# A change to a kernel

A Trainium2 kernel in Tile. Each change is traced through the code before it is run; then its result is given, and at the end why.

## The inputs

From the reference program:

~~~python
D_MODEL = 2048
BATCH = 1
SEQ = 256
DEPTH = 2
N_EVEN = (DEPTH + 1) // 2
N_ODD = DEPTH // 2
DN_ALPHA = (2.0 * DEPTH) ** 0.25
DN_BETA = (8.0 * DEPTH) ** -0.25
LN_EPS = 1e-5
CS_BLOCK = 128
POOL_WIDTH = D_MODEL // 2
POOL_WINDOWS = (2, 4, 8, 16)
POOL_GROUPS = len(POOL_WINDOWS)
POOL_GROUP_DIM = POOL_WIDTH // POOL_GROUPS
SB_HEADS = 8
SB_HEAD_DIM = (D_MODEL - POOL_WIDTH) // SB_HEADS
SB_WIDTH = SB_HEADS * SB_HEAD_DIM
SB_BLOCK = 128
EVEN_IN = POOL_WIDTH + 3 * SB_WIDTH
EVEN_MIX = POOL_WIDTH + SB_WIDTH
SGU_WIDTH = D_MODEL
SGU_GROUPS = 8
SGU_GROUP_DIM = SGU_WIDTH // SGU_GROUPS
SGU_CHUNK = 128
ODD_IN = 2 * SGU_WIDTH
FFN_DIM = 5632
N_EXPERTS = 8
TOP_K = 2
EXPERT_DIM = 1408
kernel_name = 'hybrid_pool_stickbreak_sgu_moe_deepnorm'
_first_inputs = setup_inputs
_narrow_inputs = setup_inputs
~~~

The reference program's inputs, by name, type and shape:

~~~text
x: float32 [1, 256, 2048]
even_w_in: float32 [1, 2048, 4096]
even_pool_w: float32 [1, 4, 256, 256]
even_pool_scale: float32 [1, 1024]
even_w_out: float32 [1, 2048, 2048]
even_ln1_g: float32 [1, 2048]
even_ln1_b: float32 [1, 2048]
even_ffn_w_gu: float32 [1, 2048, 11264]
even_ffn_w_down: float32 [1, 5632, 2048]
even_ln2_g: float32 [1, 2048]
even_ln2_b: float32 [1, 2048]
odd_w_in: float32 [1, 2048, 4096]
odd_sgu_ln_g: float32 [1, 2048]
odd_sgu_ln_b: float32 [1, 2048]
odd_sgu_w: float32 [1, 8, 128, 128]
odd_sgu_b: float32 [1, 8, 128]
odd_w_out: float32 [1, 2048, 2048]
odd_ln1_g: float32 [1, 2048]
odd_ln1_b: float32 [1, 2048]
odd_router: float32 [1, 2048, 8]
odd_moe_w_gu: float32 [1, 8, 2048, 2816]
odd_moe_w_down: float32 [1, 8, 1408, 2048]
odd_ln2_g: float32 [1, 2048]
odd_ln2_b: float32 [1, 2048]
~~~

## The kernel

This version passes the check below.

~~~python
import math
from contextlib import ExitStack
import numpy as np
import concourse.bass as bass
import concourse.tile as tile
from concourse import mybir
F32 = mybir.dt.float32
F32R = mybir.dt.float32r
BF16 = mybir.dt.bfloat16
I32 = mybir.dt.int32
AF = mybir.ActivationFunctionType
ALU = mybir.AluOpType
AX = mybir.AxisListType
P = 128
D = 2048
KC = D // P
NT = 2
CB = 512
NCB = D // CB
WINDOWS = (2, 4, 8, 16)
NEXP = 8
FF_BLOCKS = 5632 // CB
EXP_W = (512, 512, 384)
EXP_KC = 1408 // P
ALPHA = 4.0 ** 0.25
EPS = 1e-5
RSQRT_MAGIC = float(0x5F3759DF)
C_IDENT = 0
C_LT = 128
C_ONE = 256
C_IOTA1 = 384
C_IOTA8 = 512
C_MAIN = 520
C_NSUF = C_MAIN
C_NONE = C_NSUF + 128
C_NEG = C_NONE + 128
C_BAND = C_NEG + 128
C_ALL = C_BAND + 4 * 384
def make_consts():
    c = np.zeros((P, C_ALL), np.float32)
    i = np.arange(P)
    c[:, C_IDENT:C_IDENT + P] = np.eye(P)
    c[:, C_NSUF:C_NSUF + P] = np.where(i[:, None] >= i[None, :], -1.0, 0.0)
    c[:, C_NONE:C_NONE + P] = -1.0
    c[:, C_NEG:C_NEG + P] = np.where(i[:, None] >= i[None, :], -1e30, 0.0)
    c[:, C_LT:C_LT + P] = i[:, None] < i[None, :]
    c[:, C_ONE:C_ONE + P] = 1.0
    c[:, C_IOTA1:C_IOTA1 + P] = i[None, :] + 1
    c[:, C_IOTA8:C_IOTA8 + NEXP] = np.arange(NEXP)[None, :] - NEXP
    pos = np.arange(2 * P)
    for g, w in enumerate(WINDOWS):
        cnt = np.minimum(pos + 1, w).astype(np.float32)
        s, t = pos[:, None], pos[None, :]
        m = np.where((s <= t) & (s > t - w), np.float32(1.0) / cnt[None, :], np.float32(0.0))
        m = (m - np.eye(2 * P, dtype=np.float32)).astype(np.float32)
        o = C_BAND + g * 384
        c[:, o:o + 256] = m[:P]
        c[:, o + 256:o + 384] = m[P:, P:]
    return c
class Trunk:
    def __init__(self, ctx, tc, i, out):
        self.ctx, self.tc, self.nc, self.i, self.out = ctx, tc, tc.nc, i, out
    def pool(self, name, bufs=1, side=None, space=None):
        kw = {} if space is None else {"space": space}
        return self.tc.tile_pool(name=name, bufs=bufs, side=side, **kw)
    def acc(self):
        return self.pacc.tile([P, CB], F32, tag="acc", name="acc")
    def ps(self):
        return self.pps.tile([P, CB], F32, tag="ps", name="ps")
    def unit(self, name, dt=F32R, shape=None):
        return self.punit.tile(shape or [P, 8, P], dt, tag="unit", name=name)
    def after(self, ins, fence):
        if fence is not None:
            self.tc.add_manual_dep(ins.ins, fence.ins.name, mybir.DependencyInfo(
                mybir.DependencyClass.NoSync, mybir.DependencyReason.DATA), reason="order")
    def load_raw(self, src, kc, w, parts=1, tiles=None):
        src = src.rearrange("p (k n) -> p k n", k=kc)
        if tiles is None:
            raw = self.praw.tile([P, kc, w], F32, tag="raw", name="raw")
            tiles = [raw[:, q:q + kc // parts, :] for q in range(0, kc, kc // parts)]
        step = kc // len(tiles)
        for q, r in enumerate(tiles):
            self.nc.sync.dma_start(r, src[:, q * step:(q + 1) * step, :])
        return tiles
    def split(self, tiles, kc, w):
        nc = self.nc
        fence = self.fences.pop(0) if self.fences else None
        wh = self.pw.tile([P, kc, w], F32R, tag="wh", name="wh")
        wl = self.pw.tile([P, kc, w], F32R, tag="wl", name="wl")
        step = kc // len(tiles)
        for q, raw in enumerate(tiles):
            qs = slice(q * step, (q + 1) * step)
            self.after(nc.scalar.copy(wh[:, qs, :], raw), fence)
            self.after(nc.vector.tensor_tensor(wl[:, qs, :], raw, wh[:, qs, :].bitcast(F32), ALU.subtract), fence)
        return wh, wl
    def load_split(self, src, kc, w, parts=1):
        return self.split(self.load_raw(src, kc, w, parts), kc, w)
    def mm3(self, acc, xh, xl, wh, wl, first, last):
        mm = self.nc.tensor.matmul
        mm(acc, xh, wh, start=first, stop=False)
        mm(acc, xh, wl, start=False, stop=False)
        mm(acc, xl, wh, start=False, stop=last)
    def blocks(self, groups, lhs, tiles, w=CB):
        accs = {t: self.acc() for t in tiles}
        n = sum(g[2] for g in groups)
        k0 = 0
        for wh, wl, kc in groups:
            for t in tiles:
                for j in range(kc):
                    k = k0 + j
                    xh, xl = lhs(k, t)
                    self.mm3(accs[t][:, :w], xh, xl, wh[:, j, :], wl[:, j, :], k == 0, k == n - 1)
            k0 += kc
        return accs
    def block(self, groups, lhs, t, w=CB):
        return self.blocks(groups, lhs, [t], w)[t]
    def split_evac(self, src, hi, lo):
        self.nc.scalar.copy(hi, src)
        return self.nc.vector.tensor_tensor(lo, src, hi.bitcast(F32), ALU.subtract)
    def transpose4(self, src, n=4):
        ps = self.ps()
        for j in range(n):
            self.nc.tensor.transpose(ps[:, j * P:(j + 1) * P], src[:, j * P:(j + 1) * P], self.ident)
        return ps
    def load_gb(self, g, b):
        res = []
        for v in (g, b):
            cols = []
            for half in range(2):
                r = self.unit("gb", F32, [P, 1024])
                self.nc.sync.dma_start(r, v[half * 1024:(half + 1) * 1024].partition_broadcast(P))
                cols += [r[:, :CB], r[:, CB:]]
            res.append(cols)
        return res
    def stats_tile(self):
        return self.psm.tile([P, NCB, 6], F32, tag="stats", name="stats", bufs=4)
    def rstd(self, stats):
        nc, s = self.nc, self.psm
        mv = s.tile([P, 2], F32, tag="mv", name="mv", bufs=4)
        nc.vector.bn_aggr(mv, stats)
        v = s.tile([P, 1], F32, tag="lnv", name="lnv", bufs=4)
        y = s.tile([P, 1], F32, tag="lny", name="lny", bufs=4)
        q = s.tile([P, 1], F32, tag="lnq", name="lnq", bufs=4)
        nc.vector.tensor_scalar(v, mv[:, 1:2], EPS, None, ALU.add)
        nc.vector.tensor_scalar(y.bitcast(I32), v.bitcast(I32), -0.5, RSQRT_MAGIC, ALU.mult, ALU.add)
        for _ in range(3):
            nc.vector.scalar_tensor_tensor(q, y, v, y, ALU.mult, ALU.mult)
            nc.vector.tensor_scalar(q, q, -0.5, 1.5, ALU.mult, ALU.add)
            self.last = nc.vector.tensor_tensor(y, y, q, ALU.mult)
        return mv[:, 0:1], y
    def nmr(self, mean, rstd):
        r = self.psm.tile([P, 1], F32, tag="nmr", name="nmr", bufs=4)
        self.nc.vector.scalar_tensor_tensor(r, mean, -1.0, rstd, ALU.mult, ALU.mult)
        return r
    def ln_apply(self, x, mean, rstd, G, B, out=None):
        v = self.nc.vector
        v.scalar_tensor_tensor(x, x, mean, G, ALU.subtract, ALU.mult)
        v.scalar_tensor_tensor(x if out is None else out, x, rstd, B, ALU.mult, ALU.add)
    def add_stats(self, t, n, acc, stats, first):
        nc = self.nc
        hs = self.h[t][:, n * CB:(n + 1) * CB]
        if first:
            nc.vector.scalar_tensor_tensor(hs, hs, ALPHA, acc, ALU.mult, ALU.add)
        else:
            nc.vector.tensor_tensor(hs, hs, acc, ALU.add)
        if stats is not None:
            nc.vector.bn_stats(stats[:, n, :], hs)
    def ln_to_lhs(self, t, stats, which, xT):
        nc = self.nc
        mean, rstd = self.rstd(stats)
        self.fences += [self.last] * (1 if t == 0 else 7)
        gc, bc = self.lncols[:, 2 * which, :], self.lncols[:, 2 * which + 1, :]
        for half in range(2):
            xh = self.unit("xh")
            xl = self.unit("xl")
            for q in range(2):
                n = half * 2 + q
                hs = self.h[t][:, n * CB:(n + 1) * CB]
                nc.vector.tensor_scalar(hs, hs, mean, rstd, ALU.subtract, ALU.mult)
                ps = self.transpose4(hs).rearrange("p (c t) -> p c t", c=4)
                f = self.pln.tile([P, 4, P], F32, tag="lnT", name="lnT")
                for j in range(4):
                    c = n * 4 + j
                    nc.scalar.activation(f[:, j, :], ps[:, j, :], AF.Identity, bias=bc[:, c:c + 1],
                                         scale=gc[:, c:c + 1])
                self.split_evac(f, xh[:, q * 4:q * 4 + 4, :], xl[:, q * 4:q * 4 + 4, :])
            xT[t, half] = (xh, xl)
    def finish_h(self, G, B):
        v = self.nc.vector
        def piece(t, n, fence):
            hs = self.h[t][:, n * CB:(n + 1) * CB]
            self.after(v.tensor_tensor(hs, hs, G[n], ALU.mult), fence)
            v.tensor_tensor(hs, hs, B[n], ALU.add)
        self.todo = [(t, n, piece) for n in range(NCB) for t in range(NT)]
    def flush(self, fence, k=2):
        for _ in range(min(k, len(self.todo))):
            t, n, piece = self.todo.pop(0)
            piece(t, n, fence)
    @staticmethod
    def lhs_of(xT):
        def lhs(k, t):
            xh, xl = xT[t, k // 8]
            return xh[:, k % 8, :], xl[:, k % 8, :]
        return lhs
    def even_mixer(self):
        nc, i = self.nc, self.i
        xT = {}
        first = []
        def load_x(t, half):
            xh, xl = self.unit("x0h"), self.unit("x0l")
            raw = self.praw.tile([P, 8, P], F32, tag="raw", name="xraw")
            nc.sync.dma_start(raw, i["xT"][t, half].rearrange("p (k n) -> p k n", k=8))
            for q in range(2):
                qs = slice(q * 4, q * 4 + 4)
                self.split_evac(raw[:, qs, :], xh[:, qs, :], xl[:, qs, :])
            xT[t, half] = (xh, xl)
        for kg in range(4):
            if kg % 2 == 0:
                load_x(0, kg // 2)
            first.append((*self.load_split(i["even_w_in"][0, kg], 4, CB, parts=2 if kg == 0 else 1), 4))
            if kg % 2 == 0:
                load_x(1, kg // 2)
        self.load_consts()
        lhs = self.lhs_of(xT)
        with self.pool("att", side="right") as pa:
            self.pa = pa
            self.ca = pa.tile([P, C_ALL - C_MAIN], F32, tag="ca", name="ca", bufs=1)
            self.band = self.ca[:, C_BAND - C_MAIN:]
            self.nsuf = self.ca[:, 0:P]
            self.none = self.ca[:, P:2 * P]
            self.poolw = pa.tile([P, 4, 2, 256], F32, tag="poolw", name="poolw", bufs=1)
            self.pscale = pa.tile([P, 8], F32, tag="pscale", name="pscale", bufs=1)
            self.negm = pa.tile([P, P], BF16, tag="negm", name="negm", bufs=1)
            self.identb = pa.tile([P, P], BF16, tag="identb", name="identb", bufs=1)
            self.mixA = None
            self.mixP = None
            v = {}
            qk = {}
            for n in range(8):
                groups = first if n == 0 else [
                    (*self.load_split(i["even_w_in"][n, kg], 4, CB), 4) for kg in range(4)]
                if n == 2:
                    nc.sync.dma_start(self.ca, i["consts"][:, C_MAIN:C_ALL])
                    nc.vector.tensor_copy(self.negm, self.ca[:, 2 * P:3 * P])
                    nc.vector.tensor_copy(self.identb, self.ident)
                    nc.sync.dma_start(self.poolw, i["even_pool_w"].rearrange("p (g c d) -> p g c d", g=4, c=2))
                    nc.sync.dma_start(self.pscale, i["even_pool_scale"])
                if n == 0:
                    for t in range(NT):
                        v[t] = self.unit("v", F32, [P, 1024])
                if 2 <= n < 6:
                    qk[n] = self.unit("qkT", F32, [P, 4, 2 * P])
                if n == 6:
                    self.p = {}
                both = self.blocks(groups, lhs, range(NT)) if n == 0 else None
                for t in range(NT):
                    acc = both[t] if n == 0 else self.block(groups, lhs, t)
                    if n < 2:
                        nc.scalar.copy(v[t][:, n * CB:(n + 1) * CB], acc)
                    elif n < 6:
                        tok = pa.tile([P, CB], F32, tag="tok", name="tok", bufs=2)
                        nc.scalar.mul(tok, acc, 1.0 / math.sqrt(P) if n % 2 == 0 else 1.0)
                        ps = self.transpose4(tok).rearrange("p (c t) -> p c t", c=4)
                        nc.vector.tensor_copy(qk[n][:, :, t * P:(t + 1) * P], ps)
                    else:
                        p = pa.tile([P, CB], F32, tag="p", name="p", bufs=3)
                        nc.scalar.copy(p, acc)
                        self.p[t] = p
                        self.pool_mixer(n - 6, t)
                if n in (3, 5):
                    self.attention((n - 3) // 2, qk[n - 1], qk[n], v)
        mixA, mixP = self.mixA, self.mixP
        def mlhs(k, t):
            m = mixA if k < 8 else mixP
            return m[t][0][:, k % 8, :], m[t][1][:, k % 8, :]
        return mlhs
    def attention(self, half, qT, kT, v):
        nc, pa = self.nc, self.pa
        if self.mixA is None:
            self.mixA = {t: (self.unit("mAh"), self.unit("mAl")) for t in range(NT)}
        W = 3 * P
        for hl in range(4):
            head = half * 4 + hl
            Z = self.ps()
            mm = nc.tensor.matmul
            mm(Z[:, 0:256], kT[:, hl, 0:P], qT[:, hl, :], start=True, stop=False, skip_group_check=True)
            mm(Z[:, 256:W], kT[:, hl, P:], qT[:, hl, P:], start=False, stop=False, skip_group_check=True)
            mm(Z[:, 0:P], self.identb, self.negm, start=False, stop=False, skip_group_check=True)
            mm(Z[:, 256:W], self.identb, self.negm, start=False, stop=False, skip_group_check=True)
            L = pa.tile([P, W], F32, tag="attL", name="attL", bufs=2)
            nc.scalar.activation(L, Z[:, :W], AF.Abs)
            nc.scalar.activation(L, L, AF.Exp, scale=-1.0)
            nc.scalar.activation(L, L, AF.Ln, bias=1.0)
            nc.vector.scalar_tensor_tensor(L, Z[:, :W], 0.0, L, ALU.max, ALU.add)
            mm(Z[:, :W], self.nsuf, L, start=False, stop=False, skip_group_check=True)
            mm(Z[:, P:256], self.none, L[:, 256:W], start=False, stop=True, skip_group_check=True)
            a = pa.tile([P, W], F32, tag="atta", name="atta", bufs=2)
            nc.scalar.activation(a, Z[:, :W], AF.Exp)
            O = self.ps()
            hs = slice(head * P, (head + 1) * P)
            mm(O[:, 0:256], v[0][:, hs], a[:, 0:256], start=True, stop=False, skip_group_check=True)
            mm(O[:, P:256], v[1][:, hs], a[:, 256:W], start=False, stop=True, skip_group_check=True)
            for t in range(NT):
                hi, lo = self.mixA[t]
                self.split_evac(O[:, t * P:(t + 1) * P], hi[:, head, :], lo[:, head, :])
    def pool_mixer(self, n, t):
        nc, pa = self.nc, self.pa
        mm = nc.tensor.matmul
        if self.mixP is None:
            self.mixP = {}
        if t not in self.mixP:
            self.mixP[t] = (self.unit("mPh"), self.unit("mPl"))
        hi, lo = self.mixP[t]
        for gl in range(2):
            g = n * 2 + gl
            bo = g * 384
            ps = self.ps()
            for c in range(2):
                cs = slice(gl * 256 + c * P, gl * 256 + (c + 1) * P)
                o = ps[:, c * P:(c + 1) * P]
                if t == 0:
                    mm(o, self.p[0][:, cs], self.band[:, bo:bo + P], start=c == 0, stop=True, skip_group_check=True)
                else:
                    mm(o, self.p[0][:, cs], self.band[:, bo + P:bo + 256], start=c == 0, stop=False,
                       skip_group_check=True)
                    mm(o, self.p[1][:, cs], self.band[:, bo + 256:bo + 384], start=False, stop=True,
                       skip_group_check=True)
            dT = pa.tile([P, 2, P], F32, tag="dT", name="dT", bufs=2)
            nc.scalar.copy(dT, ps[:, 0:256].rearrange("p (c t) -> p c t", c=2))
            y = self.ps()
            for d in range(2):
                for c in range(2):
                    mm(y[:, d * P:(d + 1) * P], self.poolw[:, g, c, d * P:(d + 1) * P], dT[:, c, :],
                       start=d == 0 and c == 0, stop=c == 1, skip_group_check=True)
            for d in range(2):
                ch = g * 2 + d
                sc = self.pscale[:, ch:ch + 1]
                ys = y[:, d * P:(d + 1) * P]
                nc.scalar.mul(hi[:, ch, :], ys, sc)
                nc.vector.scalar_tensor_tensor(lo[:, ch, :], ys, sc, hi[:, ch, :].bitcast(F32),
                                               ALU.mult, ALU.subtract)
    def out_proj(self, w, lhs, g, b, router=None):
        stats = [self.stats_tile() for _ in range(NT)]
        for n in range(NCB):
            groups = [(*self.load_split(w[n, kg], 4, CB), 4) for kg in range(4)]
            if n == NCB - 1:
                G, B = self.load_gb(g, b)
                if router is not None:
                    self.load_ahead()
            for t in range(NT):
                acc = self.block(groups, lhs, t)
                self.add_stats(t, n, acc, stats[t], True)
                if router is not None:
                    if n > 0:
                        router(t, n - 1)
                    if n == NCB - 1:
                        router(t, n)
        return stats, G, B
    def ffn(self, xT, G, B):
        nc, i = self.nc, self.i
        lhs = self.lhs_of(xT)
        stats = [self.stats_tile() for _ in range(NT)]
        with self.pool("ffn", side="right") as pf:
            def gate_up(j):
                accs = {}
                hT = {}
                for u in range(2):
                    groups = [(*self.load_split(i["even_ffn_gu"][j, u, kg], 4, CB), 4) for kg in range(4)]
                    for t in range(NT):
                        accs[u, t] = self.block(groups, lhs, t)
                        if j == 1 or (j == 0 and u == 1):
                            self.flush(self.lo_ins)
                        if u == 1:
                            hT[t] = self.swiglu(pf, accs[0, t], accs[1, t], CB, 4, "f")
                return hT
            def down(j, hT, last):
                groups = [(*self.load_split(i["even_ffn_down"][j, n], 4, CB), 4) for n in range(NCB)]
                order = [(t, n) for t in range(NT) for n in range(NCB)] if last else \
                        [(t, n) for n in range(NCB) for t in range(NT)]
                G = B = None
                if last:
                    G, B = self.load_gb(i["even_ln2_g"], i["even_ln2_b"])
                for t, n in order:
                    acc = self.block([groups[n]], lambda k, t: (hT[t][0][:, k, :], hT[t][1][:, k, :]), t)
                    self.add_stats(t, n, acc, stats[t] if last else None, j == 0)
                return G, B
            prev = None
            self.finish_h(G, B)
            self.lo_ins = None
            for j in range(FF_BLOCKS):
                hT = gate_up(j)
                if prev is not None:
                    down(j - 1, prev, False)
                prev = hT
            G, B = down(FF_BLOCKS - 1, prev, True)
        return stats, G, B
    def swiglu(self, pf, gate, up, w, nch, tag):
        nc = self.nc
        s = self.pln.tile([P, CB], F32, tag="lnT", name="silu")
        nc.scalar.activation(s[:, :w], gate[:, :w], AF.Silu)
        nc.vector.tensor_tensor(s[:, :w], s[:, :w], up[:, :w], ALU.mult)
        ps = self.transpose4(s, nch)
        hi = pf.tile([P, 4, P], F32R, tag="hTh", name="hTh", bufs=4)
        lo = pf.tile([P, 4, P], F32R, tag="hTl", name="hTl", bufs=4)
        pv = ps[:, :w].rearrange("p (c t) -> p c t", c=nch)
        self.lo_ins = self.split_evac(pv, hi[:, :nch, :], lo[:, :nch, :])
        return hi, lo
    def sgu(self, xT, G0, B0):
        nc, i = self.nc, self.i
        lhs = self.lhs_of(xT)
        mix = {}
        with self.pool("sgu", side="right") as pg:
            wT = pg.tile([P, 8, P], F32, tag="sguw", name="sguw", bufs=1)
            bB = pg.tile([P, 8, P], F32, tag="sgub", name="sgub", bufs=1)
            v = {(t, hf): pg.tile([P, 1024], F32, tag="sguv", name="sguv", bufs=4)
                 for t in range(NT) for hf in range(2)}
            mT = {}
            self.finish_h(G0, B0)
            stats = [self.stats_tile() for _ in range(NT)]
            G = B = None
            for n in range(8):
                groups = [(*self.load_split(i["odd_w_in"][n, kg], 4, CB), 4) for kg in range(4)]
                if n == 1:
                    nc.sync.dma_start(wT, i["odd_sgu_w"].rearrange("p (g t) -> p g t", g=8))
                    nc.sync.dma_start(bB.rearrange("p g t -> p (g t)"), i["odd_sgu_b"].partition_broadcast(P))
                    nc.gpsimd.affine_select(wT, wT, pattern=[[0, 8], [1, P]], compare_op=ALU.is_ge, fill=0.0,
                                            base=0, channel_multiplier=-1)
                if n == 3:
                    G, B = self.load_gb(i["odd_sgu_ln_g"], i["odd_sgu_ln_b"])
                for t in range(NT):
                    acc = self.block(groups, lhs, t)
                    if n < 4:
                        vs = v[t, n // 2][:, (n % 2) * CB:(n % 2 + 1) * CB]
                        nc.scalar.activation(vs, acc, AF.Gelu_apprx_tanh)
                        bs = nc.vector.bn_stats(stats[t][:, n, :], vs)
                        if n in (1, 2):
                            self.flush(bs)
                        if n == 3:
                            mean, rstd = self.rstd(stats[t])
                            for q in range(4):
                                vs = v[t, q // 2][:, (q % 2) * CB:(q % 2 + 1) * CB]
                                self.ln_apply(vs, mean, rstd, G[q], B[q])
                                ps = self.ps()
                                for j in range(4):
                                    c = q * 4 + j
                                    nc.tensor.matmul(ps[:, j * P:(j + 1) * P],
                                                     v[t, q // 2][:, (c % 8) * P:(c % 8 + 1) * P],
                                                     wT[:, c // 2, :], start=True, stop=True)
                                if q % 2 == 0:
                                    mT[t, q // 2] = self.unit("mT", F32)
                                nc.vector.tensor_tensor(
                                    mT[t, q // 2][:, (q % 2) * 4:(q % 2) * 4 + 4, :].rearrange(
                                        "p (g c) t -> p g c t", c=2),
                                    ps.rearrange("p (g c t) -> p g c t", g=2, c=2),
                                    bB[:, q * 2:q * 2 + 2, :].unsqueeze(2).to_broadcast([P, 2, 2, P]),
                                    ALU.add)
                    else:
                        q = n - 4
                        u = pg.tile([P, CB], F32, tag="sguu", name="sguu", bufs=2)
                        nc.scalar.activation(u, acc, AF.Gelu_apprx_tanh)
                        ps = self.transpose4(u).rearrange("p (c t) -> p c t", c=4)
                        m = self.pln.tile([P, 4, P], F32, tag="lnT", name="sgum")
                        cs = slice((q % 2) * 4, (q % 2) * 4 + 4)
                        nc.vector.tensor_tensor(m, ps, mT[t, q // 2][:, cs, :], ALU.mult)
                        if q % 2 == 0:
                            mix[t, q // 2] = (self.unit("mxh"), self.unit("mxl"))
                        hi, lo = mix[t, q // 2]
                        self.split_evac(m, hi[:, cs, :], lo[:, cs, :])
        return self.lhs_of(mix)
    def router_prep(self, pm):
        nc, i = self.nc, self.i
        self.gR = pm.tile([P, KC, NEXP], F32, tag="gR", name="gR", bufs=1)
        bR = pm.tile([P, KC, NEXP], F32, tag="bR", name="bR", bufs=1)
        cols = pm.tile([P, 2, KC], F32, tag="rcols", name="rcols", bufs=1)
        red = pm.tile([P, 2 * NEXP], F32, tag="rred", name="rred", bufs=1)
        self.rows = pm.tile([P, 2 * NEXP], F32, tag="rrows", name="rrows", bufs=1)
        nc.sync.dma_start(bR, i["odd_router"].rearrange("p (k e) -> p k e", k=KC))
        nc.sync.dma_start(cols, i["ln_cols"][:, 4 * KC:].rearrange("p (a c) -> p a c", a=2))
        for a, dst in ((0, self.gR), (1, bR)):
            nc.vector.tensor_tensor(dst, bR, cols[:, a, :].unsqueeze(2).to_broadcast([P, KC, NEXP]), ALU.mult)
            nc.vector.tensor_reduce(red[:, a * NEXP:(a + 1) * NEXP], dst.rearrange("p k e -> p e k"), AX.X, ALU.add)
        ps = self.ps()
        nc.tensor.matmul(ps[:, :2 * NEXP], self.c[:, C_ONE:C_ONE + P], red, start=True, stop=True)
        nc.vector.tensor_copy(self.rows, ps[:, :2 * NEXP])
        self.lg = self.acc()
    def router_step(self, t, n):
        nc = self.nc
        ps = self.transpose4(self.h[t][:, n * CB:(n + 1) * CB])
        rT = self.pln.tile([P, CB], F32, tag="lnT", name="rT")
        nc.scalar.copy(rT, ps)
        for j in range(4):
            k = n * 4 + j
            nc.tensor.matmul(self.lg[:, t * NEXP:(t + 1) * NEXP], rT[:, j * P:(j + 1) * P], self.gR[:, k, :],
                             start=k == 0 and t == 0, stop=k == KC - 1, skip_group_check=True)
    def load_ahead(self):
        self.ahead = []
        for u in range(2):
            for kg in range(4):
                n = u * 4 + kg
                tiles = None
                if 4 <= n < 7:
                    tiles = [self.unit("ahead", F32, [P, 2, CB]) for _ in range(2)]
                elif n == 7:
                    tiles = [self.pm.tile([P, 4, P], F32, tag="hTh", name="ahead", bufs=4).rearrange(
                        "p a b -> p (a b)").unsqueeze(1) for _ in range(4)]
                self.ahead.append(self.load_raw(self.i["odd_moe_gu"][0, u, kg], 4, CB, tiles=tiles))
        tiles = [self.pm.tile([P, 4, P], F32, tag="hTl", name="ahead", bufs=4).rearrange(
            "p a b -> p (a b)").unsqueeze(1) for _ in range(4)]
        self.ahead.append(self.load_raw(self.i["odd_moe_gu"][0, 2, 0], 4, CB, tiles=tiles))
    def moe_raw(self, src, kc, w):
        self.turn += 1
        tiles = None
        if self.turn % 5 == 0 and kc == 4 and self.turn > 0:
            tiles = [self.unit("raw", F32, [P, 2, w]) for _ in range(2)]
        return self.load_raw(src, kc, w, tiles=tiles)
    def moe(self, pm, stats, G, B):
        self.turn = 0
        nc, tc, i = self.nc, self.tc, self.i
        xtok = {}
        sel, pos1, gg = {}, {}, {}
        mm = nc.tensor.matmul
        for t in range(NT):
            gg[t] = pm.tile([P, 2 * P], F32R, tag="gg", name="gg", bufs=2)
            nc.vector.tensor_copy(gg[t][:, :P], self.ident)
            nc.gpsimd.memset(gg[t][:, P:].bitcast(F32), 0.0)
        for t in range(NT):
            mean, rstd = self.rstd(stats[t])
            if t == 0:
                self.fences += [self.last]
            nmr = self.nmr(mean, rstd)
            lrow = pm.tile([P, NEXP], F32, tag="lrow", name="lrow", bufs=2)
            logits = pm.tile([P, NEXP], F32, tag="logits", name="logits", bufs=2)
            nc.vector.scalar_tensor_tensor(lrow, self.rows[:, :NEXP], nmr, self.rows[:, NEXP:],
                                           ALU.mult, ALU.add)
            nc.vector.scalar_tensor_tensor(logits, self.lg[:, t * NEXP:(t + 1) * NEXP], rstd, lrow,
                                           ALU.mult, ALU.add)
            sel[t], gates = self.top2(logits)
            if t == 1:
                self.fences += [self.last] * 3
            gv = gg[t][:, P:P + 2 * NEXP].rearrange("p (e s) -> p e s", s=2)
            nc.scalar.copy(gv[:, :, 0], gates)
            nc.vector.tensor_tensor(gv[:, :, 1], gates, gv[:, :, 0].bitcast(F32), ALU.subtract)
            pp = self.ps()
            mm(pp[:, :NEXP], self.c[:, C_LT:C_LT + P], sel[t], start=True, stop=t == 0)
            if t == 1:
                mm(pp[:, :NEXP], self.c[:, C_ONE:C_ONE + P], sel[0], start=False, stop=True)
            pos1[t] = pm.tile([P, NEXP], F32, tag="pos1", name="pos1", bufs=2)
            nc.vector.scalar_tensor_tensor(pos1[t], pp[:, :NEXP], 1.0, sel[t], ALU.add, ALU.mult)
            for half in range(2):
                xtok[t, half] = (self.unit("xth", shape=[P, 1024]), self.unit("xtl", shape=[P, 1024]))
            for n in range(NCB):
                hs = self.h[t][:, n * CB:(n + 1) * CB]
                if t:
                    nc.scalar.activation(hs, hs, AF.Identity, bias=nmr, scale=rstd)
                    nc.vector.tensor_tensor(hs, hs, G[n], ALU.mult)
                    nc.vector.tensor_tensor(hs, hs, B[n], ALU.add)
                else:
                    self.ln_apply(hs, mean, rstd, G[n], B[n])
                xh, xl = xtok[t, n // 2]
                cs = slice((n % 2) * CB, (n % 2 + 1) * CB)
                nc.scalar.copy(xh[:, cs], hs)
                nc.gpsimd.tensor_tensor(xl[:, cs], hs, xh[:, cs].bitcast(F32), ALU.subtract)
        cnt = self.ps()
        mm(cnt[:, :NEXP], self.c[:, C_ONE:C_ONE + P], sel[0], start=True, stop=False)
        mm(cnt[:, :NEXP], self.c[:, C_ONE:C_ONE + P], sel[1], start=False, stop=True)
        most = pm.tile([P, 1], I32, tag="most", name="most", bufs=1)
        nc.vector.tensor_reduce(most, cnt[:, :NEXP], AX.X, ALU.max)
        fstats = [self.stats_tile() for _ in range(NT)]
        gat = self.gather(xtok, [pos1[t][:, 0:2] for t in range(NT)], gg, 0, 0)
        for q in range(4):
            gat[3](q)
        for e in range(NEXP):
            cur = gat
            hT = self.expert_up(e, cur, e % 2)
            step = None
            if e % 2 and e + 1 < NEXP:
                gat = self.gather(xtok, [pos1[t][:, e + 1:e + 3] for t in range(NT)], gg, e + 1, 0)
                step = gat[3]
            self.expert_down(e, cur, e % 2, hT, e == 0, fstats if e == NEXP - 1 else None, step)
        G, B = self.load_gb(i["odd_ln2_g"], i["odd_ln2_b"])
        self.turn = -10000
        most_v = nc.values_load(most[0:1, 0:1], min_val=0, max_val=2 * P)
        with tc.If(most_v > P):
            pr = pm.tile([P, NT, NEXP], F32, tag="pr", name="pr", bufs=1)
            for t in range(NT):
                nc.vector.tensor_copy(pr[:, t, :], pos1[t])
            with tc.For_i(0, NEXP) as e:
                gat = self.gather(xtok, [pr[:, t, 0:1] for t in range(NT)], gg, 0, P, num=1)
                for q in range(4):
                    gat[3](q)
                hT = self.expert_up(e, gat, 0)
                self.expert_down(e, gat, 0, hT, False, None)
                sh = pm.tile([P, NT, 3 * NEXP], F32, tag="sh", name="sh", bufs=1)
                for t in range(NT):
                    gv = gg[t][:, P:P + 2 * NEXP]
                    nc.vector.tensor_copy(sh[:, t, :NEXP], pr[:, t, :])
                    nc.vector.tensor_copy(sh[:, t, NEXP:], gv.bitcast(F32))
                    nc.vector.tensor_copy(pr[:, t, 0:NEXP - 1], sh[:, t, 1:NEXP])
                    nc.vector.tensor_copy(gv[:, 0:2 * NEXP - 2], sh[:, t, NEXP + 2:3 * NEXP])
            for t in range(NT):
                for n in range(NCB):
                    nc.vector.bn_stats(fstats[t][:, n, :], self.h[t][:, n * CB:(n + 1) * CB])
        k = 0
        for t in range(NT):
            mean, rstd = self.rstd(fstats[t])
            nmr = self.nmr(mean, rstd)
            for n in range(NCB):
                hs = self.h[t][:, n * CB:(n + 1) * CB]
                if k % 3 == 2:
                    self.ln_apply(hs, mean, rstd, G[n], B[n])
                else:
                    nc.scalar.activation(hs, hs, AF.Identity, bias=nmr, scale=rstd)
                    nc.vector.tensor_tensor(hs, hs, G[n], ALU.mult)
                    nc.gpsimd.tensor_tensor(hs, hs, B[n], ALU.add)
                nc.sync.dma_start(self.out[t * P:(t + 1) * P, n * CB:(n + 1) * CB], hs)
                k += 1
    def top2(self, logits):
        nc, s = self.nc, self.pm
        vec = nc.vector
        def small(tag, w=NEXP):
            return s.tile([P, w], F32, tag=tag, name=tag, bufs=2)
        m8 = small("m8")
        vec.max(m8, logits)
        eq = small("eq")
        i8 = self.c[:, C_IOTA8:C_IOTA8 + NEXP]
        idx = small("idx", 1)
        ohs = []
        for r in range(2):
            if r == 0:
                vec.tensor_scalar(eq, logits, m8[:, 0:1], None, ALU.is_equal)
            else:
                vec.scalar_tensor_tensor(eq, logits, m8[:, 1:2], ohs[0], ALU.is_equal, ALU.is_gt)
            vec.tensor_tensor(eq, eq, i8, ALU.mult)
            vec.tensor_reduce(idx, eq, AX.X, ALU.min)
            oh = small(f"oh{r}")
            vec.tensor_scalar(oh, i8, idx, None, ALU.is_equal)
            ohs.append(oh)
        ex = small("ex", 1)
        w1 = small("w1", 1)
        w2 = small("w2", 1)
        vec.tensor_tensor(ex, m8[:, 1:2], m8[:, 0:1], ALU.subtract)
        nc.scalar.activation(ex, ex, AF.Exp)
        vec.tensor_scalar(w1, ex, 1.0, None, ALU.add)
        vec.reciprocal(w1, w1)
        vec.tensor_tensor(w2, ex, w1, ALU.mult)
        sel = small("sel")
        gates = small("gates")
        self.last = vec.tensor_tensor(sel, ohs[0], ohs[1], ALU.add)
        vec.tensor_scalar(gates, ohs[0], w1, None, ALU.mult)
        vec.scalar_tensor_tensor(gates, ohs[1], w2, gates, ALU.mult, ALU.add)
        return sel, gates
    def gather(self, xtok, pos, gg, e, offset, num=2):
        nc, pm = self.nc, self.pm
        mm = nc.tensor.matmul
        Dt = []
        for t in range(NT):
            d = pm.tile([P, 2, P], F32R, tag="Dt", name="Dt", bufs=2)[:, :num, :]
            for p in range(num):
                if offset:
                    nc.vector.tensor_scalar(d[:, p, :], self.iota1, float(offset), pos[t][:, p:p + 1],
                                            ALU.add, ALU.is_equal)
                else:
                    nc.vector.tensor_scalar(d[:, p, :], self.iota1, pos[t][:, p:p + 1], None, ALU.is_equal)
            Dt.append(d)
        xe = {}
        us = {}
        def quarter(q):
            for part in range(2):
                if q % (3 - num) == 0:
                    us[part] = self.unit("xe", shape=[P, (3 - num) * 4, num * P])
                u = us[part][:, q % (3 - num) * 4:q % (3 - num) * 4 + 4, :]
                for r in range(2):
                    ps = self.ps()
                    for j in range(2):
                        o = ps[:, j * num * P:(j + 1) * num * P]
                        c = q * 4 + r * 2 + j
                        cs = slice((c % 8) * P, (c % 8 + 1) * P)
                        for t in range(NT):
                            mm(o, xtok[t, c // 8][part][:, cs], Dt[t].rearrange("p a b -> p (a b)"),
                               start=j == 0 and t == 0, stop=t == 1, skip_group_check=True)
                    nc.scalar.copy(u[:, r * 2:r * 2 + 2, :],
                                   ps[:, :2 * num * P].rearrange("p (c t) -> p c t", c=2))
                xe[q, part] = u
        DTs, gss = [], []
        for p in range(num):
            ps = self.ps()
            for t in range(NT):
                mm(ps[:, t * 256:(t + 1) * 256], Dt[t][:, p, :], gg[t], start=t == 0, stop=True,
                   skip_group_check=True)
            DT = pm.tile([P, NT, P], F32R, tag="DT", name="DT", bufs=3)
            pv = ps.rearrange("p (a b) -> p a b", a=2)
            nc.scalar.copy(DT, pv[:, :, 0:P])
            gs = pm.tile([P, 1], F32, tag="gs", name="gs", bufs=4)
            nc.vector.tensor_reduce(gs, pv[:, :, P + 2 * (e + p):P + 2 * (e + p) + 2], AX.XY, ALU.add)
            DTs.append(DT)
            gss.append(gs)
        return xe, DTs, gss, quarter
    def expert_up(self, e, gat, p):
        i, pm = self.i, self.pm
        xe = gat[0]
        def lhs(k, t):
            ts = slice(p * P, (p + 1) * P)
            return xe[k // 4, 0][:, k % 4, ts], xe[k // 4, 1][:, k % 4, ts]
        hT = []
        for b, w in enumerate(EXP_W):
            accs = []
            for u in range(2):
                groups = []
                for kg in range(4):
                    if b < 2:
                        src = i["odd_moe_gu"][e, b * 2 + u, kg]
                    else:
                        src = i["odd_moe_gu2"][e, u, kg]
                    raw = self.ahead.pop(0) if self.ahead else self.moe_raw(src, 4, w)
                    groups.append((*self.split(raw, 4, w), 4))
                accs.append(self.block(groups, lhs, 0, w))
            hT.append(self.swiglu(pm, accs[0], accs[1], w, w // P, "m"))
        return hT
    def expert_down(self, e, gat, p, hT, first, stats, step=None):
        nc, i, pm = self.nc, self.i, self.pm
        DT, gs = gat[1][p], gat[2][p]
        def lhs(k, t):
            return hT[k // 4][0][:, k % 4, :], hT[k // 4][1][:, k % 4, :]
        for n in range(NCB):
            if step is not None:
                step(n)
            groups = []
            for kg, kc in enumerate((4, 4, 3)):
                o = kg * 4 * CB * P
                src = i["odd_moe_down"][e, n][o:o + kc * CB * P].rearrange("(p m) -> p m", p=P)
                groups.append((*self.split(self.moe_raw(src, kc, CB), kc, CB), kc))
            acc = self.block(groups, lhs, 0)
            yh = pm.tile([P, CB], F32R, tag="yh", name="yh", bufs=2)
            yl = pm.tile([P, CB], F32R, tag="yl", name="yl", bufs=1)
            nc.scalar.mul(yh, acc, gs)
            nc.vector.scalar_tensor_tensor(yl, acc, gs, yh.bitcast(F32), ALU.mult, ALU.subtract)
            for t in range(NT):
                ps = self.ps()
                nc.tensor.matmul(ps, DT[:, t, :], yh, start=True, stop=False)
                nc.tensor.matmul(ps, DT[:, t, :], yl, start=False, stop=True)
                self.add_stats(t, n, ps, None if stats is None else stats[t], first)
    def load_consts(self):
        nc, i = self.nc, self.i
        nc.sync.dma_start(self.c, i["consts"][:, 0:C_MAIN])
        nc.sync.dma_start(self.lncols, i["ln_cols"][:, :4 * KC].rearrange("p (a c) -> p a c", a=4))
    def build(self):
        nc, ctx, i = self.nc, self.ctx, self.i
        e = ctx.enter_context
        pc = e(self.pool("const"))
        self.psm = e(self.pool("small"))
        self.pln = e(self.pool("ln", 2))
        self.praw = e(self.pool("raw", 4))
        self.pw = e(self.pool("w", 4))
        self.punit = e(self.pool("units", 18))
        self.pacc = e(self.pool("acc", 4, space=bass.MemoryType.PSUM))
        self.pps = e(self.pool("ps", 4, space=bass.MemoryType.PSUM))
        self.c = pc.tile([P, C_MAIN], F32, tag="c", name="c")
        self.fences = []
        self.lncols = pc.tile([P, 4, KC], F32, tag="lncols", name="lncols")
        self.ident = self.c[:, C_IDENT:C_IDENT + P]
        self.iota1 = self.c[:, C_IOTA1:C_IOTA1 + P]
        nc.scalar.preload_act_table_set("natural_log_exp_and_others")
        mlhs = self.even_mixer()
        ph = e(self.pool("h", side="right"))
        self.h = [ph.tile([P, D], F32, tag=f"h{t}", name=f"h{t}") for t in range(NT)]
        for t in range(NT):
            nc.sync.dma_start(self.h[t], i["x"][t * P:(t + 1) * P, :])
        stats, G, B = self.out_proj(i["even_w_out"], mlhs, i["even_ln1_g"], i["even_ln1_b"])
        xT = {}
        for t in range(NT):
            self.ln_to_lhs(t, stats[t], 0, xT)
        stats, G, B = self.ffn(xT, G, B)
        xT = {}
        for t in range(NT):
            self.ln_to_lhs(t, stats[t], 1, xT)
        mlhs = self.sgu(xT, G, B)
        pm = e(self.pool("moe", side="right"))
        self.pm = pm
        self.router_prep(pm)
        stats, G, B = self.out_proj(i["odd_w_out"], mlhs, i["odd_ln1_g"], i["odd_ln1_b"], self.router_step)
        self.moe(pm, stats, G, B)
def trunk_kernel(tc, i, out):
    with ExitStack() as ctx:
        Trunk(ctx, tc, i, out).build()
def pack_cols(w, cols, kgroups, width):
    kc = w.shape[0] // (P * kgroups)
    v = np.stack([w[:, c:c + width] for c in cols])
    v = v.reshape(len(cols), kgroups, kc, P, width)
    return np.ascontiguousarray(v.transpose(0, 1, 3, 2, 4)).reshape(len(cols), kgroups, P, kc * width)
def layouts(x, even_w_in, even_pool_w, even_pool_scale, even_w_out, even_ln1_g, even_ln1_b,
            even_ffn_w_gu, even_ffn_w_down, even_ln2_g, even_ln2_b,
            odd_w_in, odd_sgu_ln_g, odd_sgu_ln_b, odd_sgu_w, odd_sgu_b, odd_w_out,
            odd_ln1_g, odd_ln1_b, odd_router, odd_moe_w_gu, odd_moe_w_down,
            odd_ln2_g, odd_ln2_b):
    a = {}
    x2 = np.ascontiguousarray(x[0])
    a["x"] = x2
    a["xT"] = np.ascontiguousarray(
        x2.reshape(NT, P, 2, 8, P).transpose(0, 2, 4, 3, 1)).reshape(NT, 2, P, 8 * P)
    a["consts"] = make_consts()
    cols = [3072, 3584, 1024, 2048, 1536, 2560, 0, 512]
    a["even_w_in"] = pack_cols(even_w_in[0], cols, 4, CB)
    a["even_pool_w"] = np.ascontiguousarray(
        even_pool_w[0].reshape(4, 2, P, 256).transpose(2, 0, 1, 3)).reshape(P, 4 * 2 * 256)
    a["even_pool_scale"] = np.ascontiguousarray(even_pool_scale[0].reshape(8, P).T)
    wo = pack_cols(even_w_out[0], range(0, D, CB), 4, CB)
    a["even_w_out"] = np.ascontiguousarray(wo[:, [2, 3, 0, 1]])
    for n, v in (("even_ln1_g", even_ln1_g), ("even_ln1_b", even_ln1_b), ("even_ln2_g", even_ln2_g),
                 ("even_ln2_b", even_ln2_b), ("odd_ln1_g", odd_ln1_g), ("odd_ln1_b", odd_ln1_b),
                 ("odd_ln2_g", odd_ln2_g), ("odd_ln2_b", odd_ln2_b),
                 ("odd_sgu_ln_g", odd_sgu_ln_g), ("odd_sgu_ln_b", odd_sgu_ln_b)):
        a[n] = np.ascontiguousarray(v[0])
    ff = FF_BLOCKS * CB
    cols = [c for j in range(FF_BLOCKS) for c in (j * CB, ff + j * CB)]
    a["even_ffn_gu"] = pack_cols(even_ffn_w_gu[0], cols, 4, CB).reshape(FF_BLOCKS, 2, 4, P, 4 * CB)
    wd = even_ffn_w_down[0].reshape(FF_BLOCKS, 4, P, NCB, CB)
    a["even_ffn_down"] = np.ascontiguousarray(wd.transpose(0, 3, 2, 1, 4)).reshape(FF_BLOCKS, NCB, P, 4 * CB)
    a["odd_w_in"] = pack_cols(odd_w_in[0], [2048, 2560, 3072, 3584, 0, 512, 1024, 1536], 4, CB)
    a["ln_cols"] = np.ascontiguousarray(np.stack(
        [v[0].reshape(KC, P).T for v in (even_ln1_g, even_ln1_b, even_ln2_g, even_ln2_b, odd_ln1_g, odd_ln1_b)],
        axis=1)).reshape(P, 6 * KC)
    a["odd_sgu_w"] = np.ascontiguousarray(odd_sgu_w[0].transpose(2, 0, 1)).reshape(P, 8 * P)
    a["odd_sgu_b"] = np.ascontiguousarray(odd_sgu_b[0].reshape(8 * P))
    a["odd_w_out"] = pack_cols(odd_w_out[0], range(0, D, CB), 4, CB)
    a["odd_router"] = np.ascontiguousarray(
        odd_router[0].reshape(KC, P, NEXP).transpose(1, 0, 2)).reshape(P, KC * NEXP)
    ed = EXP_KC * P
    gu = odd_moe_w_gu[0]
    a["odd_moe_gu"] = np.stack([pack_cols(gu[x], [0, ed, CB, ed + CB], 4, CB) for x in range(NEXP)])
    a["odd_moe_gu2"] = np.stack([pack_cols(gu[x], [2 * CB, ed + 2 * CB], 4, EXP_W[2]) for x in range(NEXP)])
    wd = odd_moe_w_down[0].reshape(NEXP, EXP_KC, P, NCB, CB)
    a["odd_moe_down"] = np.concatenate(
        [np.ascontiguousarray(wd[:, k:k + kc].transpose(0, 3, 2, 1, 4)).reshape(NEXP, NCB, P * kc * CB)
         for k, kc in ((0, 4), (4, 4), (8, 3))], axis=2)
    return a
def build_nc(shapes):
    import concourse.bacc as bacc
    nc = bacc.Bacc("TRN2", target_bir_lowering=False, num_devices=1, dynamic_dma_scratch_size=1024)
    i = {n: nc.dram_tensor(f"in_{n}_dram", s, F32, kind="ExternalInput").ap() for n, s in shapes.items()}
    out = nc.dram_tensor("out_0_dram", (NT * P, D), F32, kind="ExternalOutput").ap()
    with tile.TileContext(nc) as tc:
        trunk_kernel(tc, i, out)
    return nc
def kernel(**inputs):
    from concourse.bass_utils import run_bass_kernel_spmd as run
    a = layouts(**{n: np.asarray(v) for n, v in inputs.items()})
    nc = build_nc({n: v.shape for n, v in a.items()})
    r = run(nc, [{f"in_{n}_dram": v for n, v in a.items()}], core_ids=[0])
    return r.results[0]["out_0_dram"].reshape(1, NT * P, D)
~~~

## The check

Each version is built for the chip and then run in the instruction-level simulator with its race detector on. The run must end, and the outputs must be finite and agree with the reference within bounds. A version can fail by a data race, a semaphore race, a deadlock, NaN or inf, wrong values, a read of memory that it has not written, or a refusal by the build. The simulator fills memory that was never written with NaN and refuses most reads of bytes that still belong to an earlier tile. Tile gives a tile its slot at its first write; tiles of one tag take their slots in the order in which the code first writes them, while other ready work may be reordered; a deadlock over slots is found when the kernel is built. The race detector takes semaphore waits and drains, with what follows from them, as order. Queue order serves between TensorE's matmuls and transposes, except in the row-tile case below; on another engine it does not order a compute instruction's write after an earlier compute instruction's read, whatever the distance. It also counts as data races, when nothing orders them, two engines on one PSUM bank and 32-partition quadrant, reads included; two matmuls from different row tiles of one tiling mode into one bank and quadrant; and two Pool instructions in which different Q7 cores both read or both write the same 16 partitions, the cores being counted from each operand's start partition. A wait on an engine's compute instruction covers its earlier compute instructions. Most reads of SBUF or PSUM bytes last written under another tensor's name are refused, padding included.

## Change 1, to the kernel above

~~~diff
--- before.py
+++ after.py
@@ -510,7 +510,7 @@
     def moe_raw(self, src, kc, w):
         self.turn += 1
         tiles = None
-        if self.turn % 5 == 0 and kc == 4 and self.turn > 0:
+        if self.turn % 7 == 0 and kc == 4 and self.turn > 0:
             tiles = [self.unit("raw", F32, [P, 2, w]) for _ in range(2)]
         return self.load_raw(src, kc, w, tiles=tiles)
     def moe(self, pm, stats, G, B):
@@ -749,8 +749,8 @@
         pc = e(self.pool("const"))
         self.psm = e(self.pool("small"))
         self.pln = e(self.pool("ln", 2))
-        self.praw = e(self.pool("raw", 4))
-        self.pw = e(self.pool("w", 4))
+        self.praw = e(self.pool("raw", 6))
+        self.pw = e(self.pool("w", 3))
         self.punit = e(self.pool("units", 18))
         self.pacc = e(self.pool("acc", 4, space=bass.MemoryType.PSUM))
         self.pps = e(self.pool("ps", 4, space=bass.MemoryType.PSUM))
~~~

### Trace

1. Hunks in order.
 - `moe_raw`: the modulus goes from 5 to 7. It decides which MoE raw loads use two tiles of tag `unit` instead of one tile of tag `raw`.
 - `self.praw`: tag `raw` goes from 4 slots to 6.
 - `self.pw`: tags `wh` and `wl` go from 4 slots each to 3 each.
 - No shape, index, PSUM pool or operand changes.

2. Space. A `raw` slot is at most 4 × 512 × 4 = 8192 bytes per partition, so two more cost 16384. `wh` and `wl` are each `[P, 4, 512]` F32R, 8192 bytes, so one slot fewer of each returns 16384. The net change is zero, so space that sufficed before still suffices.

3. `moe_raw`, modulus 7. `self.turn` starts at 0 in `moe`. Expert 0 needs 24 up loads, of which 9 pop from `self.ahead`, leaving turns 1 to 15; turns 7 and 14 pass `kc == 4` or not by position. Up loads all have kc = 4, so both take units. Its down loads are turns 16 to 27, in triples (4, 4, 3): turn 21 is the third of its triple (16–18, 19–21), has kc = 3, and uses `raw`. Do the units still fit? `xtok` holds 8 and one gather's `xe` holds 8 (4 quarters × 2 parts), leaving 2 of 18, exactly one split load. Each such pair is read only by its own `split`, and then freed. After `self.turn = -10000` the test `self.turn > 0` blocks the path in the loop. Nothing here is newly tight.

4. `praw` at 6. More slots only loosen the order of loads against splits. `split` reads each raw tile in one scalar copy and one vector subtract, both tracked by Tile. The `ahead` loads likewise only gain room.

5. `pw` at 3, ordinary projections. In `even_mixer`, n = 0, `blocks` goes group by group with t inside: group 0 finishes for both t before group 1, so its slot returns for group 3. For n ≥ 1, `self.block(groups, lhs, t)` runs t = 0 over groups 0–3, then t = 1. Is there a cycle? Group 3's `wh` needs group 0's slot, held until t = 1's matmuls on group 0. Those write a different acc. Its first write (k = 0) only has to follow the first write of t = 0's acc, which is also at k = 0 and needs only group 0. With ready work free to move ahead, t = 1 can run groups 0–2 while t = 0 lacks group 3. No cycle is forced; the same shape covers `out_proj`, `gate_up` and `sgu`. It costs overlap only.

6. MoE. `expert_up` and `expert_down` call `block(groups, lhs, 0, w)` with a single tile, so group 0 is free after its only use, and 3 slots suffice.

7. `down` in `ffn`. Here `groups` holds four loads, one per n, and each block uses `[groups[n]]` alone. With `last` false, the order is (0,0), (1,0), (0,1), (1,1), … : group 0 is done after two blocks, and group 3 takes its slot. This closes.

8. `down(FF_BLOCKS - 1, prev, True)`. The order is `[(t, n) for t in range(NT) for n in range(NCB)]`: (0,0), (0,1), (0,2), (0,3), (1,0), … . Groups 0, 1, 2 take the three `wh` and `wl` slots. Group 3's `wh` needs a slot; the first to come free in code order is group 0's, whose last reader is block (1,0). Can (1,0) move ahead, as in step 5? Each block opens its own `acc` tile, and first writes of tag `acc` follow code order. The acc of (1,0) therefore may not be first written before the acc of (0,3), whose first matmul reads `wh` of group 3.

9. The chain: `wh` 3 waits for release of `wh` 0; that waits for matmuls of (1,0); these wait for the first write of acc (0,3); that waits for `wh` 3. Do groups 1 or 2 give a way out? Their last readers are (1,1) and (1,2), whose accs come later still. Four `acc` slots do not help: the block is the order of first writes. With four `wh` slots all groups were resident and the chain never formed.

10. Weighing. Space is neutral, the unit pattern stays within its slots, and the projections need only reordering. The last FFN down-projection closes a slot cycle whatever the schedule, and it is found at scheduling time, before any run could show values or races. The forecast is a deadlock over `wh`/`wl` slots.

Verdict before the run: it deadlocks (chance of passing: 4 in 100).

### Result

The version deadlocked.

~~~text
DeadlockException: Deadlock detected!
Tile wh_6501 (needed by I-6503, InstTensorCopy from kernel.py::93) is waiting for a slot of tag 'wh' (without tag= or offset=, a tile's tag is its name) of pool 'w' (bufs=3); all of that tag's slots are held by wh_6483, wh_6489, wh_6495.
Tile raw_6921 (needed by I-6922, InstDMACopy from kernel.py::83) is waiting for a slot of tag 'raw' (without tag= or offset=, a tile's tag is its name) of pool 'raw' (bufs=6); all of that tag's slots are held by raw_6499, raw_6789, raw_6795, raw_6801, raw_6807, raw_6915.
If the tiles on a line above must be live at the same time, raise bufs= for their tag or give some of them another tag.
  line 847, in kernel: nc = build_nc({n: v.shape for n, v in a.items()})
  line 841, in build_nc: with tile.TileContext(nc) as tc:
~~~

## Trying a fix

Steps 8 and 9 found it. In `down(FF_BLOCKS - 1, prev, True)`, wh_6501 is group 3; wh_6483, wh_6489 and wh_6495 are groups 0 to 2, filling bufs=3. The raw_6921 line is likely backed-up later loads. One repair is to retire group 0 before group 3's block.

~~~diff
--- before.py
+++ after.py
@@ -376,6 +376,5 @@
             def down(j, hT, last):
                 groups = [(*self.load_split(i["even_ffn_down"][j, n], 4, CB), 4) for n in range(NCB)]
-                order = [(t, n) for t in range(NT) for n in range(NCB)] if last else \
-                        [(t, n) for n in range(NCB) for t in range(NT)]
+                order = [(t, n) for n in range(NCB) for t in range(NT)]
                 G = B = None
                 if last:
~~~

With n outermost, both readers of group 0 precede every block that needs group 3, so three slots close as in the other `down` calls; sums and statistics keep their operands. The new risk is a later cycle. In expert 0, six units of `ahead` leave four for `xe`: quarters 0 and 1 free two `wh` slots, groups 3 and 4 split, and the remaining quarters follow in turn. A pass is likely. Chance of passing: 88 in 100.

The patched version passed the check.

The run confirms that n-outermost closes the slot cycle, and that no later cycle or race shows with the modulus 7 and the new `raw` count. It tests neither alone, and the patched version was not run on a chip. The patch cures the fault and keeps the change whole. It gives up finishing t = 0's blocks before t = 1's. Loading each group only just before its first block would not mend `down` while t stays outermost: group 0 would still hold its slot until block (1,0), after block (0,3).

## Why change 1 failed

The deciding rule comes from the check's text: tiles of one tag are first written in the order in which the code writes them. It binds tag `acc`, so block (1,0) cannot pass block (0,3), however many `acc` slots are free. Before the change, four slots each of `wh` and `wl` held all four groups at once, which made the t-outermost order safe.

On a chip. The build stops while the instructions are being ordered, so no program exists and nothing reaches a chip.

The trace in hindsight. Steps 8 and 9 decide the case and hold. Step 4 is loose: the first load has `parts=2`, so `split` reads that one raw tile in two copies and two subtracts, and the raw tiles of `load_x` are read by `split_evac` in the same way, which changes nothing here.

Step 5's doubt is settled by the run. The patched version passed with three slots, so the t-outer-group-inner shape of `even_mixer`, `out_proj`, `gate_up` and `sgu` does schedule, the later `out_proj` with its router included.

Step 3's count of 8 for `xtok`, 8 for `xe` and 2 left of 18 leaves out the start of expert 0, where `load_ahead` still holds six units. Those are freed as their splits run, and turn 7 comes after all nine `ahead` loads are popped. The modulus 7 path passed along with the rest.

To carry over. When a pool loses a slot, find each place that works with more groups than the new count. A slot comes free only after the last reader of its group. Check whether, for every slot held, that reader must follow a block that needs the group still waiting, be it through another tag's first-write order or through any other dependency.
